# A change to a kernel

A Trainium2 kernel in raw Bass. Each change is traced through the code before it is run; then its result is given, and at the end why.

## The inputs

From the reference program:

~~~python
D_MODEL = 1024
BATCH = 1
SEQ = 256
DEPTH = 1
DEC_BATCH = 8
DEC_SEQ = 8
PAST_LEN = 2048
PAGE_SIZE = 128
N_META = 16
D_MIX = D_MODEL
C_A = D_MIX // 2
HEAD_A = 64
H_A = C_A // HEAD_A
C_B = D_MIX - C_A
CONV_W = 31
D_DECAY_LORA = 64
D_AAA_LORA = 64
D_GATE_LORA = 128
SHIFT_COLS = 3 * C_A + D_DECAY_LORA + D_AAA_LORA + D_GATE_LORA
IN_COLS = SHIFT_COLS + 2 * C_B
N_EXPERTS = 32
TOP_K = 4
D_FF = D_MODEL
SWIGLU_LIMIT = 7.0
SWIGLU_ALPHA = 1.702
MOE_BLOCK = 128
RMS_EPS = 1e-5
LN_EPS = 1e-5
GN_EPS = 64e-5
kernel_name = "rwkv7_conformer_conv_moe_hybrid_step"
~~~

The reference program's inputs, by name, type and shape:

~~~text
x_prompt: float32 [1, 256, 1024]
x_sample: float32 [8, 8, 1024]
state_wkv: float32 [1, 8, 8, 64, 64]
state_shift: float32 [1, 8, 1792]
state_conv: float32 [1, 8, 30, 512]
meta_tokens: float32 [16, 1024]
norm_mix: float32 [1, 1024]
w_in: float32 [1, 1024, 2816]
tshift_mu: float32 [1, 1792]
decay_w0: float32 [1, 512]
decay_w2: float32 [1, 64, 512]
iclr_a0: float32 [1, 512]
iclr_a2: float32 [1, 64, 512]
gate_g2: float32 [1, 128, 512]
k_k: float32 [1, 512]
k_a: float32 [1, 512]
r_k: float32 [1, 8, 64]
lnx_w: float32 [1, 512]
lnx_b: float32 [1, 512]
glu_b: float32 [1, 1024]
dw_weight: float32 [1, 31, 512]
dw_bias: float32 [1, 512]
conv_ln_w: float32 [1, 512]
conv_ln_b: float32 [1, 512]
w_out: float32 [1, 1024, 1024]
norm_ffn: float32 [1, 1024]
w_router: float32 [1, 1024, 32]
b_router: float32 [1, 32]
w_gate: float32 [1, 32, 1024, 1024]
b_gate: float32 [1, 32, 1024]
w_up: float32 [1, 32, 1024, 1024]
b_up: float32 [1, 32, 1024]
w_down: float32 [1, 32, 1024, 1024]
b_down: float32 [1, 32, 1024]
norm_final: float32 [1024]
~~~

## The kernel

This version passes the check below. Parts that the changes do not touch are left out, as marked.

~~~python
from contextlib import ExitStack
import concourse.bass as bass
from concourse import mybir
ALU = mybir.AluOpType
ACT = mybir.ActivationFunctionType
AX = mybir.AxisListType
F32 = mybir.dt.float32
BF16 = mybir.dt.bfloat16
I32 = mybir.dt.int32
U32 = mybir.dt.uint32
P = 128
DM = 1024
KC = DM // P
# ... lines 14 to 17 left out
NT = NPR + NSA
TILES = [(0, 128), (128, 128), (256, NT - 256)]
# ... lines 20 to 26 left out
NE, TOPK = 32, 4
LIMIT, ALPHA = 7.0, 1.702
# ... lines 29 to 32 left out
UNITS_IN = 11
UNITS_OUT = 4
UPRE = UNITS_IN + UNITS_OUT
UPAIR = 24
C = 64
NOVER = 20
NBLK = NE + NOVER + 2
PAIRS, OPAIRS = NE // 2, NOVER // 2
OUT_ORDER = [2, 3, 0, 1]
# ... lines 42 to 46 left out
def build(nc, a):
    ctx = ExitStack()
    with ctx:
        stage_sems = []
        def sem(name):
            return ctx.enter_context(nc.semaphore(name))
# ... lines 53 to 59 left out
        bank = ctx.enter_context(nc.psum_tensor("bank", [P, 8, 512], F32))
        ring = ctx.enter_context(nc.sbuf_tensor("ring", [P, RING, UNIT], F32))
        arena_words = 36800
        arena = ctx.enter_context(nc.sbuf_tensor("arena", [P, arena_words], F32))
        cursor = [0]
        def shaped(v, *shape):
            if len(shape) == 2:
                return v.rearrange("p (a b) -> p a b", b=shape[1])
            if len(shape) == 3:
                return v.rearrange("p (a b c) -> p a b c", b=shape[1], c=shape[2])
            return v
        def take(*shape, dt=F32):
            n = 1
            for d in shape:
                n *= d
            words = (n + 1) // 2 if dt == BF16 else n
            v = arena[:, cursor[0]:cursor[0] + words]
            cursor[0] += words
            assert cursor[0] <= arena_words, (cursor[0], arena_words)
            if dt != F32:
                v = v.bitcast(dt)
            return shaped(v, *shape)
        def b3(ap, n):
            return ap.unsqueeze(2).broadcast_to([ap.shape[0], ap.shape[1], n])
        def b2(ap, n):
            return ap.unsqueeze(1).broadcast_to([ap.shape[0], n, ap.shape[1]])
        ident = take(P)
        ones = take(P)
# ... lines 88 to 95 left out
        tribf = take(P, dt=BF16)
        onesbf = take(P, dt=BF16)
        vecA = take(80)
        vecW = take(CW * 4)
# ... lines 100 to 106 stand in the diff
        gates = take(3, NE)
        blockbase = take(NBLK)
        blocktab = take(NBLK + 2, dt=I32)
        Zc = take(NPAIR, HD)
        ZBD = take(NPAIR, P)
        mixer_start = cursor[0]
# ... lines 113 to 119 left out
        unit_used = sem("unit_used")
# ... lines 121 to 124 left out
        def load_unit(sp, t):
            if t >= RING:
                sp.wait_ge(unit_used, t - RING + 1)
# ... lines 128 to 131 left out
            else:
                u = OUT_ORDER[t - UNITS_IN]
                src = a["w_out"][0].rearrange("(c p) n -> p c n", p=P)[:, 2 * u:2 * u + 2, :]
                sp.dma_start(slot(t, DM), src).then_inc(unit_landed[t % RING], 16)
        def wait_unit(eng, t):
            eng.wait_ge(unit_landed[t % RING], 16 * (t // RING + 1))
# ... lines 138 to 141 left out
        def chain(eng, s):
            n = [0]
            def link(ins):
                n[0] += 1
                ins.then_inc(s, 1)
                eng.wait_ge(s, n[0])
            return link
        cursor[0] = mixer_end
# ... lines 150 to 165 left out
        icol, irow, ixor, itmp, rowm = [yi[:, P * i:P * i + P].bitcast(I32) for i in range(5)]
# ... lines 167 to 197 left out
        x_turned = lsem("x_turned")
# ... lines 199 to 235 left out
        with nc.Block() as block:
# ... lines 237 to 301 left out
            def _(act):
# ... lines 303 to 334 left out
                for n, cb in enumerate(order):
                    wait_proj(act, n)
                    src = bank[:, n % 4, 0:NT]
                    if cb >= NBA:
                        j = cb - NBA
                        if j < 4:
                            if j >= 2:
                                act.wait_ge(u_ready, j - 1)
                            nc.scalar.activation(uval[:, j % 2, :], src, ACT.Identity,
                                                 bias=vecA[:, V_GLU + j:V_GLU + j + 1]).then_inc(uv_ready, 1)
                        else:
                            if j >= 6:
                                act.wait_ge(u_ready, j - 5)
                            nc.scalar.activation(usig[:, j % 2, :], src, ACT.Sigmoid,
                                                 bias=vecA[:, V_GLU + j:V_GLU + j + 1]).then_inc(uv_ready, 1)
# ... lines 350 to 365 left out
                for j in range(4):
                    act.wait_ge(lora_w, j + 1)
                    nc.scalar.activation(ldT[:, j, :], bank[:, j, 0:NT], ACT.Sigmoid,
                                         bias=vecA[:, V_W0 + j:V_W0 + j + 1]).then_inc(decay_sig, 1)
                for j in range(4):
                    act.wait_ge(lora_a, j + 1)
                    nc.scalar.activation(bT[:, j, :], bank[:, 4 + j, 0:NT], ACT.Sigmoid,
                                         bias=vecA[:, V_A0 + j:V_A0 + j + 1]).then_inc(rate_sig, 1)
# ... lines 374 to 393 left out
            def _(pe):
# ... lines 395 to 448 left out
                nc.tensor.transpose(bank[0:NBA * (1 + NSEQ), 0, 0:P], lastc[:, :], ident).then_inc(last_turned, 1)
# ... lines 450 to 470 left out
            def _(dve):
# ... lines 472 to 482 left out
                V.tensor_copy(slot_iota, icol[:, 0:C])
                V.tensor_copy(exp_iota, icol[:, 0:NE])
                link(V.tensor_scalar(rowm, irow, 63, None, ALU.bitwise_and))
                link(V.tensor_scalar(itmp, ixor, 63, None, ALU.bitwise_and))
                for l in range(7):
                    last = V.tensor_scalar(geq[:, l, :], itmp[:, 0:C], float(2 ** l), None, ALU.is_ge)
                V.tensor_tensor(strict[:, 0, :], rowm[:, 0:C], icol[:, 0:C], ALU.is_lt)
                V.tensor_tensor(incl[:, 0, :], rowm[:, 0:C], icol[:, 0:C], ALU.is_le)
# ... lines 491 to 496 stand in the diff
                link(V.tensor_scalar(itmp, rowm, 3, None, ALU.logical_shift_right))
                link(V.tensor_tensor(seqrow, itmp[:, 0:NSEQ], icol[:, 0:NSEQ], ALU.is_equal))
                dve.wait_ge(x_in, 16 * 5)
                for i, (t0, n) in enumerate(TILES):
                    link(V.tensor_tensor_reduce(out=junk[0:n, :], in0=xt[0:n, i, :], in1=xt[0:n, i, :], scale=1.0,
                                                scalar=0.0, op0=ALU.mult, op1=ALU.add,
                                                accum_out=small[0:n, 8 + i:9 + i]))
                    V.tensor_scalar(small[0:n, i:i + 1], small[0:n, 8 + i:9 + i], 1.0 / DM, RMS_EPS,
# ... lines 505 to 511 left out
                for i, (t0, n) in enumerate(TILES):
                    for hb in range(2):
                        dve.wait_ge(x_turned, 2 * i + hb + 1)
# ... lines 515 to 520 left out
                def conv_steps():
                    for tap in range(CW):
                        for j in range(4):
                            w = vecW[:, 4 * tap + j:4 * tap + j + 1]
                            if tap == 0:
                                dve.wait_ge(u_ready, j + 1)
                                bias = vecA[:, V_DWB + j:V_DWB + j + 1]
# ... lines 528 to 556 left out
                for j in range(4):
                    last = V.tensor_scalar(kkT[:, j, :], kT[:, j, :], vecA[:, V_KK + j:V_KK + j + 1], None, ALU.mult)
# ... lines 559 to 567 left out
                for j in range(4):
                    last = V.tensor_scalar(tmpA[:, j, :], bT[:, j, :], vecA[:, V_KA + j:V_KA + j + 1],
# ... lines 570 to 573 left out
                for j in range(4):
                    last = V.scalar_tensor_tensor(tmpA[:, j, :], rT[:, j, :], vecA[:, V_RK + j:V_RK + j + 1],
# ... lines 576 to 581 left out
        cursor[0] = mixer_end
# ... lines 583 to 623 left out
        S = {n: lsem("scan_" + n) for n in names}
# ... lines 625 to 632 left out
        def scan_block(g):
# ... lines 634 to 636 left out
            with nc.Block() as block:
                @block.gpsimd
                def _(pool):
                    T = nc.gpsimd
# ... lines 641 to 647 left out
                    for q, c in enumerate(pair):
                        b, ts = bufs[q], CHUNKS[c]
                        for i in range(2):
                            last = T.tensor_copy(diag(b["VBD"], i), half(vT, i)[:, :, ts:ts + C])
                        last.then_inc(S["vbd_ready"], 1)
                    for q, c in enumerate(pair):
                        b, ts = bufs[q], CHUNKS[c]
                        pool.wait_ge(S["eml_ready"], c + 1)
                        for i in range(2):
                            last = T.tensor_tensor(diag(b["BtBD"], i), half(bT, i)[:, :, ts:ts + C],
# ... lines 658 to 660 left out
                        for i in range(2):
                            last = T.tensor_copy(diag(b["KqBD"], i), half(b["KqR"][:, :, 0, :], i))
                        last.then_inc(S["kqbd_ready"], 1)
                    for q, c in enumerate(pair):
                        b = bufs[q]
                        pool.wait_ge(S["vtok_ready"], c + 1)
                        for i in range(2):
                            last = T.tensor_copy(half(b["Vc"], i), diag(b["Vtok"], i))
                        last.then_inc(S["vc_ready"], 1)
                    for q, c in enumerate(pair):
# ... lines 671 to 680 left out
                        for i in range(2):
                            last = T.tensor_copy(diag(b["UnBD"], i), half(b["Un"], i))
                        last.then_inc(S["unbd_ready"], 1)
                        if c < 5:
                            pool.wait_ge(S["z_ready"], c + 1)
                            pool.wait_ge(S["y_done"], c + 1)
                            for i in range(2):
                                last = T.tensor_copy(diag(ZBD, i), half(Zc, i))
# ... lines 689 to 907 left out
                def _(dve):
                    V = nc.vector
                    dve.wait_ge(S["zeroed"], 1)
                    for q, c in enumerate(pair):
# ... lines 912 to 916 left out
                        for i in range(2):
                            last = V.tensor_tensor(diag(b["KtBD"], i), half(kT, i)[:, :, ts:ts + C],
# ... lines 919 to 929 left out
                    for q, c in enumerate(pair):
# ... lines 931 to 948 left out
                        V.tensor_tensor(b["X"], b["AbT"], b2(level0, NPAIR), ALU.mult).then_inc(S["pick_ready"], 1)
# ... lines 950 to 952 left out
                    for l, q in plan[g]:
                        b, m = bufs[q], number[(g, l, q)]
                        dve.wait_ge(S["tnt_done"], m + 1)
                        V.tensor_tensor(b["tmp"], shaped(bk(q, 1)[:, 0:NPAIR * C], NPAIR, C),
                                        b2(level[:, l, :], NPAIR), ALU.mult).then_inc(S["scan_step"], 1)
                        dve.wait_ge(S["scan_step"], m + 1)
                        V.tensor_tensor(b["T"], b["T"], b["tmp"], ALU.subtract).then_inc(S["t_ready"], 1)
                    for q, c in enumerate(pair):
# ... lines 961 to 974 left out
                        else:
# ... lines 976 to 979 left out
                            for j in range(NPAIR):
                                V.tensor_tensor(shaped(Ux[:, j, :], NSEQ, HD), b2(b["Un"][:, j, :], NSEQ),
                                                b3(seqrow, HD), ALU.mult).then_inc(S["ux_ready"], 1)
                            dve.wait_ge(S["y_done"], 6)
# ... lines 984 to 986 left out
                            for j, bi in enumerate((0, 3, 2, 1)):
                                dve.wait_ge(S["zs_done"], j + 1)
                                zn = shaped(zso[:, j, :], NSEQ, HD)
                                for i in range(2):
                                    last = V.tensor_tensor(
                                        half(zn, i), half(shaped(bk(q, bi), NSEQ, HD), i),
                                        zs[64 * i:64 * i + 64, :, j, 64 * i:64 * i + 64], ALU.add)
                                last.then_inc(S["state_sum"], 1)
                                dve.wait_ge(S["state_sum"], 6 + j)
                                V.tensor_tensor(zn, zn, b3(b["eL"][:, j, SL - 1:C:SL], HD), ALU.mult)\
                                    .then_inc(S["zso_ready"], 1)
        for g in range(3):
            scan_block(g)
        next_stage()
# ... lines 1001 to 1020 stand in the diff
        zsq = shaped(flat[:, 0:4 * NT], 4, NT)
        zvar = shaped(flat[:, 4 * NT:5 * NT], NT)
        ysq = shaped(flat[:, 6144:6144 + 4 * NT], 4, NT)
        h2T = shaped(flat[:, 0:KC * NT], KC, NT)
        at = [KC * NT]
# ... lines 1026 to 1049 left out
        cnt, extra, incA, incB, exc, sel, selt = [bit(NE) for _ in range(7)]
        ovf = bit(4)
        dg = bit(2, NOVER)
        step_n = [0]
        F = {n: lsem("f_" + n) for n in [
            "acc_in", "brows_in", "wr_in", "gffn_in", "gfin_in",
            "zmean_done", "ymean_done", "z_centered", "y_centered", "zvar_done", "yvar_done", "zvar_ready",
# ... lines 1057 to 1072 stand in the diff
            sp.wait_ge(unit_used, it * UPAIR + (UPRE + n - RING + 1))
            sp.dma_start(slot(UPRE + n, DM), src).then_inc(unit_landed[(UPRE + n) % RING], 16)
# ... lines 1075 to 1082 stand in the diff
                with eng.If(n_over > (it - PAIRS) * 2):
                    body(it)
        with nc.Block() as block:
            @block.sync
            def _(sp):
                sp.dma_start(acc[0:META, 0, :], a["meta_tokens"]).then_inc(F["acc_in"], 16)
                sp.dma_start(acc[META:P, 0, :], a["x_prompt"][0, 0:P - META, :]).then_inc(F["acc_in"], 16)
                sp.dma_start(acc[:, 1, :], a["x_prompt"][0, P - META:2 * P - META, :]).then_inc(F["acc_in"], 16)
                sp.dma_start(acc[0:META, 2, :], a["x_prompt"][0, 2 * P - META:SEQ, :]).then_inc(F["acc_in"], 16)
                sp.dma_start(acc[META:META + NSA, 2, :],
                             a["x_sample"].rearrange("s t d -> (s t) d")).then_inc(F["acc_in"], 16)
                sp.dma_start(wr, a["w_router"][0].rearrange("(p c) e -> p c e", c=KC)).then_inc(F["wr_in"], 16)
                sp.dma_start(brow[0:1, :], a["b_router"]).then_inc(F["wr_in"], 16)
                sp.dma_start(gffn, a["norm_ffn"][0].rearrange("(p c) -> p c", c=KC)).then_inc(F["gffn_in"], 16)
                for i, nm in enumerate(("b_gate", "b_up", "b_down")):
                    sp.dma_start(brows[0:NE, i, :], a[nm][0]).then_inc(F["brows_in"], 16)
# ... lines 1099 to 1105 left out
                def body(it):
                    es = [sp.value_load(blocktab[0:1, bass.ds(it * 2 + h, 1)], min_val=0, max_val=NE - 1)
# ... lines 1108 to 1110 left out
                sp.wait_ge(F["tab_ready"], 1)
                over_pairs(sp, body)
                for i in range(3):
                    sp.wait_ge(F["fin_ready"], i + 1)
                    if i == 0:
                        sp.dma_start(a["y_prompt"][0, 0:P - META, :], acc[META:P, 0, :]).then_inc(out_stored, 16)
# ... lines 1117 to 1126 left out
            def _(pool):
                T = nc.gpsimd
                T.memset(rankm, -1.0)
                T.memset(gates, 0.0).then_inc(F["rank_copied"], 1)
                pool.wait_ge(F["z_centered"], 4)
# ... lines 1132 to 1137 stand in the diff
                for n in range(9):
                    act.wait_ge(F["st_turned"], n + 1)
                    dst = sout[0:C, 4 * n:4 * n + 4, :] if n < 8 else zpT[0:C, :, :]
                    A.copy(dst, shaped(bank[0:C, 6 + n % 2, :], 4, P)).then_inc(F["st_copied"], 1)
                act.wait_ge(F["st_copied"], 9)
# ... lines 1143 to 1147 left out
                              zpT[0:C, :, :].rearrange("v j (h k) -> v (j h) k", h=2)).then_inc(out_stored, 16)
                act.wait_ge(F["zvar_ready"], 1)
                A.activation(zvar, zvar, ACT.Sqrt).then_inc(F["zroot_ready"], 1)
                act.wait_ge(F["yvar_ready"], 4)
# ... lines 1152 to 1162 stand in the diff
                        .then_inc(F["rms_ready"], 1)
                for i, (t0, n) in enumerate(TILES):
# ... lines 1165 to 1182 stand in the diff
                over_pairs(act, body)
                for i, (t0, n) in enumerate(TILES):
                    act.wait_ge(F["fin_ms"], i + 1)
                    A.activation(small[0:n, 36 + i:37 + i], small[0:n, 32 + i:33 + i], ACT.Sqrt)\
                        .then_inc(F["fin_root"], 1)
            @block.tensor
            def _(pe):
# ... lines 1190 to 1196 left out
                for n in range(9):
                    if n >= 2:
                        pe.wait_ge(F["st_copied"], n - 1)
                    for q in range(4):
                        src = zso[:, n // 2, C * (4 * (n % 2) + q):C * (4 * (n % 2) + q) + C] if n < 8 \
                            else Zc[:, q, :]
                        mm = M.transpose(bank[0:C, 6 + n % 2, q * P:q * P + P], src, ident)
                    mm.then_inc(F["st_turned"], 1)
                pe.wait_ge(F["z_centered"], 5)
                for j in range(4):
                    mm = M.matmul(bank[:, 5, 0:NT], ones, zsq[:, j, :], start=(j == 0), stop=(j == 3))
                mm.then_inc(F["zvar_done"], 1)
                pe.wait_ge(F["y_centered"], 5)
# ... lines 1210 to 1223 stand in the diff
                    wait_unit(pe, t)
                    w = slot(t, DM)
                    if u == 2:
                        pe.wait_ge(F["yT_ready"], 1)
                    if u == 0:
                        pe.wait_ge(F["yvar_ready"], 4)
                    for c in range(2):
                        cc = 2 * OUT_ORDER[u] + c
# ... lines 1232 to 1237 left out
                    mm.then_inc(unit_used, 1)
                for i, (t0, n) in enumerate(TILES):
# ... lines 1240 to 1242 left out
                    for hb in range(2):
                        if i >= 1:
                            pe.wait_ge(F["h2T_ready"], 2 * i - 1 + hb)
# ... lines 1246 to 1264 left out
                for i, (t0, n) in enumerate(TILES):
                    mm = M.matmul(bank[:, 3, NE * 3:NE * 4], onesbf[0:n, :], maskbf[0:n, i, :],
                                  start=(i == 0), stop=(i == 2))
                mm.then_inc(F["rank_done"], 1)
# ... lines 1269 to 1335 stand in the diff
                over_pairs(pe, body)
            @block.vector
            def _(dve):
                V = nc.vector
                link = chain(dve, F["dstep"])
# ... lines 1341 to 1366 left out
                for j in range(4):
                    last = V.tensor_scalar(yT[:, j, :], yT[:, j, :], vecA[:, V_LW + j:V_LW + j + 1],
# ... lines 1369 to 1373 left out
                dve.wait_ge(unit_used, UPRE)
                for i, (t0, n) in enumerate(TILES):
                    for hb in range(2):
                        o = acc[0:n, i, 512 * hb:512 * hb + 512]
# ... lines 1378 to 1384 stand in the diff
                                    ALU.mult, ALU.add).then_inc(F["ms_ready"], 1)
                for i, (t0, n) in enumerate(TILES):
                    dve.wait_ge(F["rms_ready"], i + 1)
                    link(V.reciprocal(small[0:n, 28 + i:29 + i], small[0:n, 20 + i:21 + i]))
                    V.tensor_scalar(hp[0:n, i, :].rearrange("t (c p) -> t c p", c=KC),
                                    acc[0:n, i, :].rearrange("t (p c) -> t c p", c=KC),
                                    small[0:n, 28 + i:29 + i], None, ALU.mult).then_inc(F["hp_ready"], 1)
                dve.wait_ge(F["gffn_in"], 16)
                for i, (t0, n) in enumerate(TILES):
                    for hb in range(2):
                        dve.wait_ge(F["h2_turned"], 2 * i + hb + 1)
                        V.tensor_tensor(h2T[:, 4 * hb:4 * hb + 4, t0:t0 + n],
                                        shaped(bank[:, hb, :], 4, P)[:, :, 0:n],
                                        b3(gffn[:, 4 * hb:4 * hb + 4], n), ALU.mult).then_inc(F["h2T_ready"], 1)
                dve.wait_ge(F["logits_done"], 1)
                dve.wait_ge(F["rank_copied"], 1)
# ... lines 1401 to 1407 left out
                for i, (t0, n) in enumerate(TILES):
# ... lines 1409 to 1419 left out
                    last = V.tensor_copy(maskbf[0:n, i, :], mask[0:n, i, :])
                last.then_inc(F["mask_ready"], 1)
# ... lines 1422 to 1452 left out
                V.tensor_copy(blocktab[:, 0:NE], exp_iota)
                V.memset(blockbase[:, 0:NE], 0.0)
                V.memset(blockbase[:, NE + NOVER:NBLK], 8192.0)
                V.memset(blocktab[:, NE + NOVER:NBLK], 0)
                V.tensor_copy(blocktab[:, NBLK:NBLK + 1], src[:, NE - 1:NE])
                dve.wait_ge(F["tab_done"], 1)
# ... lines 1459 to 1551 stand in the diff
                dve.wait_ge(F["gfin_in"], 16)
                for i, (t0, n) in enumerate(TILES):
                    link(V.tensor_tensor_reduce(out=hp[0:n, i, :], in0=acc[0:n, i, :], in1=acc[0:n, i, :], scale=1.0,
                                                scalar=0.0, op0=ALU.mult, op1=ALU.add,
                                                accum_out=small[0:n, 40 + i:41 + i]))
                    V.tensor_scalar(small[0:n, 32 + i:33 + i], small[0:n, 40 + i:41 + i], 1.0 / DM, RMS_EPS,
                                    ALU.mult, ALU.add).then_inc(F["fin_ms"], 1)
                for i, (t0, n) in enumerate(TILES):
                    dve.wait_ge(F["fin_root"], i + 1)
                    link(V.reciprocal(small[0:n, 44 + i:45 + i], small[0:n, 36 + i:37 + i]))
                    V.scalar_tensor_tensor(acc[0:n, i, :], acc[0:n, i, :], small[0:n, 44 + i:45 + i], gfin[0:n, :],
                                           ALU.mult, ALU.mult).then_inc(F["fin_ready"], 1)
# ... lines 1564 to 1585 left out
~~~

## The check

Each version is built for the chip and then run in the instruction-level simulator with its race detector on. The run must end, and the outputs must be finite and agree with the reference within bounds. A version can fail by a data race, a semaphore race, a deadlock, NaN or inf, wrong values, a read of memory that it has not written, or a refusal by the build. The simulator fills memory that was never written with NaN and refuses most reads of bytes that still belong to an earlier tile.

## Change 1, to the kernel above

~~~diff
--- before.py
+++ after.py
@@ -100,7 +100,8 @@
         vecS = take(NSEQ * NBA)
         slot_iota = take(C)
         exp_iota = take(NE)
-        biasT = take(3, KC, NE)
+        bias3 = take(3, DM, dt=BF16)
+        expert_row = take(NE)
         gffn = take(KC)
         small = take(64)
         rankm = take(3, NE)
@@ -491,6 +492,8 @@
                 V.tensor_scalar(row16[:, 0:1], rowm[:, 0:1], 16.0, None, ALU.is_lt)
                 link(V.memset(row16[:, 1:2], 1.0))
                 link(V.tensor_tensor(level[:, :, :], geq[:, 0:6, :], geq[:, 1:7, :], ALU.subtract))
+                link(V.tensor_scalar(itmp, irow, NE - 1, None, ALU.bitwise_and))
+                V.tensor_tensor(expert_row, itmp[:, 0:NE], icol[:, 0:NE], ALU.is_equal)
                 link(V.tensor_scalar(geq[:, 3, :], geq[:, 3, :], -1.0, 1.0, ALU.mult, ALU.add))
                 V.tensor_tensor(strict[:, 1, :], strict[:, 0, :], geq[:, 3, :], ALU.mult)
                 V.tensor_tensor(incl[:, 1, :], incl[:, 0, :], geq[:, 3, :], ALU.mult)
@@ -1001,20 +1004,26 @@
         cursor[0] = mixer_end
         acc = take(3, DM)
         hp = take(3, DM)
-        xT = take(2, KC, C)
+        gfin = take(DM)
         brows_at = cursor[0]
-        t1 = take(KC, C)
-        u1 = take(KC, C)
-        sg = take(KC, C)
-        act_ = take(2, KC, C)
-        yTm = take(KC, P)
-        ysm = take(DM)
-        Pm = take(3, P)
-        Pg = take(3, P)
+        xg = take(512)
+        xT = take(4, 2, C)
+        t1 = take(512)
+        u1 = take(512)
+        sg = take(512)
+        sw = take(512)
+        aT = take(4, 2, C)
+        ys = take(512)
+        brows = arena[:, brows_at:brows_at + 3 * DM].rearrange("p (w d) -> p w d", w=3)
+        bmid = take(3, DM, dt=BF16)
+        Pm = take(3, C)
+        Pg = take(3, 2, C)
         PgT = take(3, P)
-        rk = take(6)
-        gfin = take(DM)
-        brows = arena[:, brows_at:brows_at + 3 * DM].rearrange("p (w d) -> p w d", w=3)
+        rk = take(3)
+        esel = take(C, dt=BF16)
+        gjunk = arena[:, cursor[0]:cursor[0] + DM]
+        cursor[0] += DM
+        assert cursor[0] <= arena_words
         flat = arena[:, mixer_start:mixer_start + 8 * 4 * NT]
         sout = shaped(zsBD.rearrange("p a b -> p (a b)"), NSEQ * NPAIR, P)
         zpT = shaped(flat[:, 7488:8000], NPAIR, P)
@@ -1057,16 +1066,15 @@
             "zroot_ready", "yvar_ready", "yroot_ready", "z_affine", "z_sig", "zT_ready", "yT_ready", "dstep",
             "st_turned", "st_copied", "wout_done", "acc_ready", "ms_ready", "rms_ready", "hp_ready", "h2_turned",
             "h2T_ready", "logits_done", "ntop_ready", "eg_ready", "mask_ready", "rank_done", "diag_ready",
-            "tab_done", "tab_ready", "bias_turned", "bias_ready",
-            "p_ready", "pg_ready", "xg_done", "x_ready", "g_read", "u_read", "d_read", "t1_ready", "sg_ready",
-            "act_ready", "pgt_done", "pgt_ready", "ytm_ready", "ytr_done", "ysm_ready", "cmb_done", "cmb_read",
-            "mstep", "fin_ms", "fin_root", "fin_ready", "rank_copied"]}
+            "tab_done", "tab_ready", "bias_ready",
+            "p_ready", "pg_ready", "esel_ready", "xg_done", "xg_ready", "x_turned", "x_ready", "g_done", "u_done",
+            "t1_ready", "sg_ready", "act_ready", "a_turned", "aT_ready", "y_done", "ys_ready", "pgt_done",
+            "pgt_ready", "cmb_done", "cmb_read", "mstep", "pstep", "fin_ms", "fin_root", "fin_ready", "rank_copied"]}
         def gate_src(w, e, u):
             return w[0][bass.ds(e, 1)].rearrange("o (p c) n -> p (o c) n", c=KC)[:, 2 * u:2 * u + 2, :]
         def down_src(w, e, u):
             return w[0][bass.ds(e, 1)].rearrange("o (c p) n -> p (o c) n", p=P)[:, 2 * u:2 * u + 2, :]
-        UNITS = [(w, h, u) for w, h in (("w_gate", 0), ("w_up", 0), ("w_gate", 1), ("w_down", 0), ("w_up", 1),
-                                        ("w_down", 1)) for u in range(4)]
+        UNITS = [(w, h, u) for h in range(2) for w in ("w_gate", "w_up", "w_down") for u in range(4)]
         def load_expert_unit(sp, it, n, experts):
             w, h, u = UNITS[n]
             src = (down_src if w == "w_down" else gate_src)(a[w], experts[h], u)
@@ -1075,8 +1083,7 @@
         def wait_expert_unit(pe, it, n):
             t = UPRE + n
             pe.wait_ge(unit_landed[t % RING], it * (16 * UPAIR // RING) + 16 * (t // RING + 1))
-        def used_through(eng, it, n):
-            eng.wait_ge(unit_used, it * UPAIR + (UPRE + n))
+        CMB_BANKS = [6, 7, 0, 1, 6, 7]
         def over_pairs(eng, body, first=PAIRS):
             n_over = eng.value_load(blocktab[0:1, NBLK:NBLK + 1], min_val=0, max_val=NOVER)
             with eng.Fori(first, PAIRS + OPAIRS) as it:
@@ -1132,6 +1139,15 @@
                 T.tensor_tensor(zsq, zT, zT, ALU.mult).then_inc(F["z_centered"], 1)
                 pool.wait_ge(F["y_centered"], 4)
                 T.tensor_tensor(ysq, yT, yT, ALU.mult).then_inc(F["y_centered"], 1)
+                pool.wait_ge(F["brows_in"], 48)
+                pstep = chain(pool, F["pstep"])
+                pstep(T.tensor_copy(bias3[0:NE], brows[0:NE]))
+                pstep(T.tensor_tensor(brows[0:NE], brows[0:NE], bias3[0:NE], ALU.subtract))
+                pstep(T.tensor_copy(bmid[0:NE], brows[0:NE]))
+                pstep(T.tensor_tensor(brows[0:NE], brows[0:NE], bmid[0:NE], ALU.subtract))
+                pstep(T.tensor_copy(bias3[NE:2 * NE], bmid[0:NE]))
+                pstep(T.tensor_copy(bias3[2 * NE:3 * NE], brows[0:NE]))
+                nc.gpsimd.sem_inc(F["bias_ready"], 1)
             @block.scalar
             def _(act):
                 A = nc.scalar
@@ -1152,11 +1168,6 @@
                 A.activation(ysq, ysq, ACT.Sqrt).then_inc(F["yroot_ready"], 1)
                 act.wait_ge(F["z_affine"], 4)
                 A.activation(zsq, zT, ACT.Sigmoid).then_inc(F["z_sig"], 1)
-                act.wait_ge(F["bias_turned"], 1)
-                A.copy(biasT[:, 0:2, :, :].rearrange("p w c e -> p (w c e)"), bank[:, 6, :])\
-                    .then_inc(F["bias_ready"], 1)
-                A.copy(biasT[:, 2:3, :, :].rearrange("p w c e -> p (w c e)"), bank[:, 7, 0:KC * NE])\
-                    .then_inc(F["bias_ready"], 1)
                 for i, (t0, n) in enumerate(TILES):
                     act.wait_ge(F["ms_ready"], i + 1)
                     A.activation(small[0:n, 20 + i:21 + i], small[0:n, 16 + i:17 + i], ACT.Sqrt)\
@@ -1165,18 +1176,22 @@
                     act.wait_ge(F["ntop_ready"], i + 1)
                     A.activation(eg[0:n, i, :], top[0:n, i, 0:TOPK], ACT.Exp, bias=ntop[0:n, i:i + 1],
                                  accum_out=esum[0:n, i:i + 1]).then_inc(F["eg_ready"], 1)
-                def sigmoid(it, h):
-                    act.wait_ge(F["t1_ready"], it * 2 + (h + 1))
+                def block_of(n):
+                    act.wait_ge(F["t1_ready"], n + 1)
                     A.activation(sg, t1, ACT.Sigmoid, scale=ALPHA).then_inc(F["sg_ready"], 1)
+                    act.wait_ge(F["xg_done"], n + 2)
+                    A.copy(xg, bank[:, 3, :]).then_inc(F["xg_ready"], 1)
+                    act.wait_ge(F["a_turned"], n + 1)
+                    A.copy(aT.rearrange("p m h s -> p (m h s)"), bank[:, 4, :]).then_inc(F["aT_ready"], 1)
+                    act.wait_ge(F["y_done"], n + 1)
+                    A.copy(ys, bank[:, 2, :]).then_inc(F["ys_ready"], 1)
+                    act.wait_ge(F["pgt_done"], n + 1)
+                    A.copy(PgT.rearrange("p i t -> p (i t)")[:, 0:NT], bank[:, 4, 0:NT]).then_inc(F["pgt_ready"], 1)
                 def body(it):
-                    sigmoid(it, 0)
-                    sigmoid(it, 1)
-                    act.wait_ge(F["pgt_done"], it + 1)
-                    act.wait_ge(F["cmb_done"], it * 6 + 1)
-                    A.copy(PgT.rearrange("p i t -> p (i t)")[:, 0:NT], bank[:, 6, 0:NT]).then_inc(F["pgt_ready"], 1)
-                    for b in range(2):
-                        act.wait_ge(F["ytr_done"], it * 2 + (b + 2))
-                        A.copy(ysm[:, 512 * b:512 * b + 512], bank[:, 4 + b, :]).then_inc(F["ysm_ready"], 1)
+                    for h in range(2):
+                        block_of(it * 2 + h)
+                act.wait_ge(F["xg_done"], 1)
+                A.copy(xg, bank[:, 3, :]).then_inc(F["xg_ready"], 1)
                 with act.Fori(0, PAIRS) as it:
                     body(it)
                 act.wait_ge(F["tab_ready"], 1)
@@ -1210,14 +1225,6 @@
                 for j in range(4):
                     M.matmul(bank[:, j, 0:NT], headones, ysq[:, j, :], start=True, stop=True)\
                         .then_inc(F["yvar_done"], 1)
-                pe.wait_ge(F["brows_in"], 48)
-                pe.wait_ge(F["st_copied"], 9)
-                for w in range(3):
-                    for c in range(KC):
-                        o = (w % 2) * KC * NE + c * NE
-                        mm = M.transpose(bank[:, 6 + w // 2, o:o + NE], brows[0:NE, w, c * P:c * P + P],
-                                         ident[0:NE, 0:NE])
-                mm.then_inc(F["bias_turned"], 1)
                 pe.wait_ge(F["zT_ready"], 1)
                 for u in range(UNITS_OUT):
                     t = UNITS_IN + u
@@ -1269,67 +1276,66 @@
                 pe.wait_ge(F["diag_ready"], 1)
                 M.matmul(bank[:, 2, 0:2 * NOVER], ones[0:NOVER, :], dg[0:NOVER, :, :].rearrange("p a b -> p (a b)"),
                          start=True, stop=True).then_inc(F["tab_done"], 1)
-                def gather(it, h, first=False):
-                    if h == 0:
-                        pe.wait_ge(F["p_ready"], it + 1)
-                    o = bank[:, 7 * h, :]
-                    for c in range(KC):
-                        for i, (t0, n) in enumerate(TILES):
-                            mm = M.matmul(o[:, c * C:c * C + C], hp[0:n, i, c * P:c * P + P],
-                                          Pm[0:n, i, C * h:C * h + C], start=(i == 0), stop=(i == 2))
+                def gather(n):
+                    pe.wait_ge(F["p_ready"], n + 1)
+                    for i, (t0, m) in enumerate(TILES):
+                        for hb in range(2):
+                            mm = M.matmul(bank[64 * hb:64 * hb + 64, 3, :], Pm[0:m, i, :],
+                                          hp[0:m, i, 512 * hb:512 * hb + 512], start=(i == 0), stop=(i == 2))
                     mm.then_inc(F["xg_done"], 1)
-                def product(it, first, o, rhs):
+                def turn_x(n):
+                    pe.wait_ge(F["xg_ready"], n + 1)
+                    for m in range(4):
+                        mm = M.transpose(bank[:, 5, m * P:m * P + P], xg[:, m * P:m * P + P], ident)
+                    mm.then_inc(F["x_turned"], 1)
+                def product(it, first, b, tokens, w3):
                     for u in range(4):
                         wait_expert_unit(pe, it, first + u)
                         w = slot(UPRE + first + u, DM)
                         for c in range(2):
-                            for m in range(KC):
-                                mm = M.matmul(o[:, m * C:m * C + C], w[:, c, m * P:m * P + P], rhs[:, 2 * u + c, :],
-                                              start=(u == 0 and c == 0 and m == 0),
-                                              stop=(u == 3 and c == 1 and m == KC - 1), skip_group_check=True)
+                            cc = 2 * u + c
+                            for hb in range(2):
+                                mm = M.matmul(bank[64 * hb:64 * hb + 64, b, :], tokens[:, cc % 4, cc // 4, :],
+                                              w[:, c, 512 * hb:512 * hb + 512], start=(cc == 0), stop=False)
                         mm.then_inc(unit_used, 1)
+                    for hb in range(2):
+                        mm = M.matmul(bank[64 * hb:64 * hb + 64, b, :], esel[0:3 * NE, :],
+                                      bias3[0:3 * NE, w3, 512 * hb:512 * hb + 512], start=False, stop=True)
+                    return mm
+                def block_of(it, h):
+                    n = it * 2 + h
+                    pe.wait_ge(F["x_ready"], n + 1)
+                    pe.wait_ge(F["esel_ready"], n + 1)
+                    pe.wait_ge(F["cmb_read"], n * 6 + 2)
+                    product(it, 12 * h, 0, xT, 0).then_inc(F["g_done"], 1)
+                    product(it, 12 * h + 4, 1, xT, 1).then_inc(F["u_done"], 1)
+                    gather(n + 1)
+                    pe.wait_ge(F["act_ready"], n + 1)
+                    for m in range(4):
+                        mm = M.transpose(bank[:, 4, m * P:m * P + P], sw[:, m * P:m * P + P], ident)
+                    mm.then_inc(F["a_turned"], 1)
+                    turn_x(n + 1)
+                    pe.wait_ge(F["aT_ready"], n + 1)
+                    product(it, 12 * h + 8, 2, aT, 2).then_inc(F["y_done"], 1)
+                    pe.wait_ge(F["pg_ready"], n + 1)
+                    for i, (t0, m) in enumerate(TILES):
+                        mm = M.transpose(bank[:, 4, i * P:i * P + m], Pg[0:m, i, :, :], ident[0:m, 0:m])
+                    mm.then_inc(F["pgt_done"], 1)
+                    pe.wait_ge(F["ys_ready"], n + 1)
+                    pe.wait_ge(F["pgt_ready"], n + 1)
+                    for i, (t0, m) in enumerate(TILES):
+                        if i == 0:
+                            pe.wait_ge(F["cmb_read"], n * 6 + 4)
+                        if i == 2:
+                            pe.wait_ge(F["cmb_read"], n * 6 + 6)
+                        for hb in range(2):
+                            M.matmul(bank[0:m, CMB_BANKS[2 * i + hb], :], PgT[64 * hb:64 * hb + 64, i, 0:m],
+                                     ys[64 * hb:64 * hb + 64, :], start=True, stop=True).then_inc(F["cmb_done"], 1)
                 def body(it):
-                    pe.wait_ge(F["x_ready"], it * 2 + 2)
-                    pe.wait_ge(F["g_read"], it * 2 + 1)
-                    product(it, 0, bank[:, 1, :], xT[:, 0])
-                    pe.wait_ge(F["u_read"], it * 2 + 1)
-                    product(it, 4, bank[:, 2, :], xT[:, 0])
-                    pe.wait_ge(F["g_read"], it * 2 + 2)
-                    product(it, 8, bank[:, 1, :], xT[:, 1])
-                    pe.wait_ge(F["act_ready"], it * 2 + 1)
-                    pe.wait_ge(F["d_read"], it * 2 + 1)
-                    product(it, 12, bank[:, 3, :], act_[:, 0])
-                    pe.wait_ge(F["u_read"], it * 2 + 2)
-                    product(it, 16, bank[:, 2, :], xT[:, 1])
-                    pe.wait_ge(F["pg_ready"], it + 1)
-                    pe.wait_ge(F["cmb_read"], it * 6 + 2)
-                    for i, (t0, n) in enumerate(TILES):
-                        mm = M.transpose(bank[:, 6, i * P:i * P + n], Pg[0:n, i, :], ident[0:n, 0:n])
-                    mm.then_inc(F["pgt_done"], 1)
-                    gather(it + 1, 0)
-                    gather(it + 1, 1)
-                    pe.wait_ge(F["act_ready"], it * 2 + 2)
-                    pe.wait_ge(F["d_read"], it * 2 + 2)
-                    product(it, 20, bank[:, 3, :], act_[:, 1])
-                    pe.wait_ge(F["ytm_ready"], it * 2 + 2)
-                    pe.wait_ge(F["ysm_ready"], it * 2 + 1)
-                    for b in range(2):
-                        for c in range(4):
-                            mm = M.transpose(bank[:, 4 + b, c * P:c * P + P], yTm[:, 4 * b + c, :], ident)
-                        mm.then_inc(F["ytr_done"], 1)
-                    pe.wait_ge(F["pgt_ready"], it + 1)
-                    pe.wait_ge(F["x_ready"], it * 2 + 4)
-                    for hb in range(2):
-                        pe.wait_ge(F["ysm_ready"], it * 2 + (hb + 2))
-                        for i, (t0, n) in enumerate(TILES):
-                            k = 3 * hb + i
-                            pe.wait_ge(F["cmb_read"], it * 6 + (k + 1))
-                            M.matmul(bank[0:n, 6 + k % 2, :], PgT[:, i, 0:n], ysm[:, 512 * hb:512 * hb + 512],
-                                     start=True, stop=True).then_inc(F["cmb_done"], 1)
-                pe.sem_inc(F["cmb_done"], 1)
-                pe.sem_inc(F["ytr_done"], 1)
-                gather(0, 0)
-                gather(0, 1)
+                    for h in range(2):
+                        block_of(it, h)
+                gather(0)
+                turn_x(0)
                 with pe.Fori(0, PAIRS) as it:
                     body(it)
                 pe.wait_ge(F["tab_ready"], 1)
@@ -1378,7 +1384,7 @@
                         V.tensor_tensor(o, o, bank[0:n, 2 * i + hb, :], ALU.add).then_inc(F["acc_ready"], 1)
                 for i, (t0, n) in enumerate(TILES):
                     dve.wait_ge(F["acc_ready"], 2 * i + 2)
-                    link(V.tensor_tensor_reduce(out=ysm[0:n, :], in0=acc[0:n, i, :], in1=acc[0:n, i, :], scale=1.0,
+                    link(V.tensor_tensor_reduce(out=gjunk[0:n, :], in0=acc[0:n, i, :], in1=acc[0:n, i, :], scale=1.0,
                                                 scalar=0.0, op0=ALU.mult, op1=ALU.add,
                                                 accum_out=small[0:n, 24 + i:25 + i]))
                     V.tensor_scalar(small[0:n, 16 + i:17 + i], small[0:n, 24 + i:25 + i], 1.0 / DM, RMS_EPS,
@@ -1459,93 +1465,67 @@
                 V.tensor_copy(blocktab[:, NE:NE + NOVER], bank[:, 2, 0:NOVER])
                 V.tensor_copy(blockbase[:, NE:NE + NOVER], bank[:, 2, NOVER:2 * NOVER]).then_inc(F["tab_ready"], 1)
                 dve.wait_ge(F["tab_ready"], 1)
-                def experts_of(it):
-                    return [dve.value_load(blocktab[0:1, bass.ds(it * 2 + h, 1)], min_val=0, max_val=NE - 1)
-                            for h in range(2)]
-                def make_p(it, es, stepped):
-                    for h in range(2):
-                        stepped(V.tensor_scalar(rk[:, 3 * h:3 * h + 3], rankm[:, :, bass.ds(es[h], 1)],
-                                                blockbase[:, bass.ds(it * 2 + h, 1)], None, ALU.subtract))
-                        for i, (t0, n) in enumerate(TILES):
-                            last = V.tensor_scalar(Pm[0:n, i, C * h:C * h + C], slot_iota[0:n, :],
-                                                   rk[0:n, 3 * h + i:3 * h + i + 1], None, ALU.is_equal)
+                def expert_of(n):
+                    return dve.value_load(blocktab[0:1, bass.ds(n, 1)], min_val=0, max_val=NE - 1)
+                def make_p(n, e, stepped):
+                    stepped(V.tensor_scalar(rk, rankm[:, :, bass.ds(e, 1)], blockbase[:, bass.ds(n, 1)], None,
+                                            ALU.subtract))
+                    for i, (t0, m) in enumerate(TILES):
+                        last = V.tensor_scalar(Pm[0:m, i, :], slot_iota[0:m, :], rk[0:m, i:i + 1], None,
+                                               ALU.is_equal)
                     last.then_inc(F["p_ready"], 1)
-                def make_pg(es):
-                    for h in range(2):
-                        for i, (t0, n) in enumerate(TILES):
-                            last = V.tensor_scalar(Pg[0:n, i, C * h:C * h + C], slot_iota[0:n, :],
-                                                   rk[0:n, 3 * h + i:3 * h + i + 1],
-                                                   gates[0:n, i, bass.ds(es[h], 1)], ALU.is_equal, ALU.mult)
+                def make_pg(e):
+                    for i, (t0, m) in enumerate(TILES):
+                        last = V.tensor_scalar(Pg[0:m, i], b2(slot_iota[0:m, :], 2), rk[0:m, i:i + 1],
+                                               gates[0:m, i, bass.ds(e, 1)], ALU.is_equal, ALU.mult)
                     last.then_inc(F["pg_ready"], 1)
-                def take_x(it, h):
-                    dve.wait_ge(F["xg_done"], it * 2 + (h + 1))
-                    V.tensor_tensor(xT[:, h], shaped(bank[:, 7 * h, :], KC, C), b3(gffn, C), ALU.mult)\
-                        .then_inc(F["x_ready"], 1)
+                    V.tensor_scalar(esel[0:3 * NE, :], ones[0:3 * NE, 0:C], expert_row[0:3 * NE, bass.ds(e, 1)], None,
+                                    ALU.mult).then_inc(F["esel_ready"], 1)
+                def take_x(n):
+                    dve.wait_ge(F["x_turned"], n + 1)
+                    g = gffn.rearrange("p (h m) -> p m h", h=2)
+                    V.tensor_tensor(xT, bank[:, 5, :].rearrange("p (m h s) -> p m h s", m=4, h=2),
+                                    g.unsqueeze(3).broadcast_to([P, 4, 2, C]), ALU.mult).then_inc(F["x_ready"], 1)
+                def block_of(n, e_next, stepped):
+                    dve.wait_ge(F["xg_done"], n + 1)
+                    dve.wait_ge(F["esel_ready"], n + 1)
+                    make_p(n + 1, e_next, stepped)
+                    dve.wait_ge(F["g_done"], n + 1)
+                    V.tensor_scalar(t1, bank[:, 0, :], LIMIT, None, ALU.min).then_inc(F["t1_ready"], 1)
+                    dve.wait_ge(F["u_done"], n + 1)
+                    stepped(V.tensor_scalar(u1, bank[:, 1, :], LIMIT, -LIMIT, ALU.min, ALU.max))
+                    stepped(V.scalar_tensor_tensor(u1, u1, 1.0, t1, ALU.add, ALU.mult))
+                    dve.wait_ge(F["sg_ready"], n + 1)
+                    V.tensor_tensor(sw, u1, sg, ALU.mult).then_inc(F["act_ready"], 1)
+                    take_x(n + 1)
+                    dve.wait_ge(F["pgt_done"], n + 1)
+                    make_pg(e_next)
+                    for i, (t0, m) in enumerate(TILES):
+                        for hb in range(2):
+                            k = 2 * i + hb
+                            dve.wait_ge(F["cmb_done"], n * 6 + (k + 1))
+                            o = acc[0:m, i, 512 * hb:512 * hb + 512]
+                            V.tensor_tensor(o, o, bank[0:m, CMB_BANKS[k], :], ALU.add).then_inc(F["cmb_read"], 1)
                 STEPS = 6
                 def body(it):
                     n = [0]
                     def stepped(ins):
                         n[0] += 1
                         ins.then_inc(F["mstep"], 1)
-                        dve.wait_ge(F["mstep"], it * STEPS + (2 + n[0]))
-                    es, es_next = experts_of(it), experts_of(it + 1)
-                    def bias(w, h):
-                        return biasT[:, w, :, bass.ds(es[h], 1)].broadcast_to([P, KC, C])
-                    def gate(h, through):
-                        used_through(dve, it, through)
-                        g = V.tensor_tensor(t1, shaped(bank[:, 1, :], KC, C), bias(0, h), ALU.add)
-                        g.then_inc(F["g_read"], 1)
-                        dve.wait_ge(F["g_read"], it * 2 + (h + 2))
-                        V.tensor_scalar(t1, t1, LIMIT, None, ALU.min).then_inc(F["t1_ready"], 1)
-                    def up(h, through):
-                        used_through(dve, it, through)
-                        V.tensor_tensor(u1, shaped(bank[:, 2, :], KC, C), bias(1, h), ALU.add)\
-                            .then_inc(F["u_read"], 1)
-                        dve.wait_ge(F["u_read"], it * 2 + (h + 2))
-                        stepped(V.tensor_scalar(u1, u1, LIMIT, -LIMIT, ALU.min, ALU.max))
-                        stepped(V.scalar_tensor_tensor(u1, u1, 1.0, t1, ALU.add, ALU.mult))
-                        dve.wait_ge(F["sg_ready"], it * 2 + (h + 1))
-                        V.tensor_tensor(act_[:, h], u1, sg, ALU.mult).then_inc(F["act_ready"], 1)
-                    def down(h, through):
-                        used_through(dve, it, through)
-                        if h == 0:
-                            dve.wait_ge(F["ytr_done"], it * 2 + 1)
-                        V.tensor_tensor(yTm[:, :, C * h:C * h + C], shaped(bank[:, 3, :], KC, C), bias(2, h),
-                                        ALU.add).then_inc(F["ytm_ready"], 1)
-                        dve.wait_ge(F["ytm_ready"], it * 2 + (h + 1))
-                        dve.sem_inc(F["d_read"], 1)
-                    gate(0, 4)
-                    dve.wait_ge(F["xg_done"], it * 2 + 2)
-                    make_p(it + 1, es_next, stepped)
-                    up(0, 8)
-                    gate(1, 12)
-                    down(0, 16)
-                    up(1, 20)
-                    take_x(it + 1, 0)
-                    take_x(it + 1, 1)
-                    dve.wait_ge(F["pgt_done"], it + 1)
-                    make_pg(es_next)
-                    down(1, 24)
-                    for hb in range(2):
-                        for i, (t0, m) in enumerate(TILES):
-                            k = 3 * hb + i
-                            dve.wait_ge(F["cmb_done"], it * 6 + (k + 2))
-                            o = acc[0:m, i, 512 * hb:512 * hb + 512]
-                            V.tensor_tensor(o, o, bank[0:m, 6 + k % 2, :], ALU.add).then_inc(F["cmb_read"], 1)
+                        dve.wait_ge(F["mstep"], it * STEPS + (1 + n[0]))
+                    es = [expert_of(it * 2 + 1), expert_of(it * 2 + 2)]
+                    for h in range(2):
+                        block_of(it * 2 + h, es[h], stepped)
                     assert n[0] == STEPS
-                for nm, k in (("g_read", 1), ("u_read", 1), ("d_read", 1), ("cmb_read", 2), ("ysm_ready", 1)):
-                    dve.sem_inc(F[nm], k)
-                first = [0]
+                dve.sem_inc(F["cmb_read"], 4)
                 def stepped0(ins):
-                    first[0] += 1
                     ins.then_inc(F["mstep"], 1)
-                    dve.wait_ge(F["mstep"], first[0])
-                dve.wait_ge(F["bias_ready"], 2)
-                es0 = experts_of(0)
-                make_p(0, es0, stepped0)
-                make_pg(es0)
-                take_x(0, 0)
-                take_x(0, 1)
+                    dve.wait_ge(F["mstep"], 1)
+                dve.wait_ge(F["bias_ready"], 1)
+                e0 = expert_of(0)
+                make_p(0, e0, stepped0)
+                make_pg(e0)
+                take_x(0)
                 with dve.Fori(0, PAIRS) as it:
                     body(it)
                 over_pairs(dve, body)
~~~

### Trace

1. The hunks in order.
- `biasT` becomes `bias3` (bf16, 3×1024) plus `expert_row` (32).
- DVE prelude: `itmp = irow & 31`, then `expert_row` from `itmp` and `icol`.
- Arena after `mixer_end`: `gfin` moves up; new `xg, xT, t1, u1, sg, sw, aT, ys` (512 words each); `brows` overlays the first six; new `bmid, esel, gjunk`; `Pm` (3×64), `Pg` (3×2×64).
- Semaphore names swapped; `UNITS` reordered per expert; `used_through` removed; `CMB_BANKS = [6, 7, 0, 1, 6, 7]`.
- Pool splits `brows` into three bf16 parts and raises `bias_ready`.
- ACT: bias copies removed; `block_of` copies banks 3, 4, 2, 4.
- PE: bias transposes removed with the waits `brows_in >= 48` and `st_copied >= 9`; new `gather` (bank 3), `turn_x` (bank 5), `product` (banks 0, 1, 2), combine.
- DVE: `gjunk` replaces `ysm`; new `make_p`, `make_pg`, `take_x`, `block_of`.

2. DVE prelude. `link(V.tensor_scalar(itmp, irow, NE - 1, ...))` overwrites `itmp`, last read by the seven `geq` compares. Two linked instructions stand between them, so that write is ordered. The new `V.tensor_tensor(expert_row, itmp[:, 0:NE], ...)` has no increment, but the next line is a `link`, whose wait precedes the later write `link(V.tensor_scalar(itmp, rowm, 3, ...))`. The rewrite of `itmp` therefore follows a completed later instruction on the same FIFO queue.

3. Space. Old MoE words: acc, hp 6144; xT 1024; t1, u1, sg 1536; act_ 1024; yTm 1024; ysm 1024; Pm, Pg, PgT 1152; rk 6; gfin 1024; total 13958. New: 6144 + 1024 + 4096 + bmid 1536 + 192 + 384 + 384 + 3 + 32 + 1024 = 14819. The permanent part grows by 1536 + 32 − 768 = 800 words. The value of `mixer_end` and the peak of other stages are in lines left out, so no total can be formed.

4. Pool split. Each step waits on `pstep`, so the copy `bias3[NE:2 * NE] <- bmid[0:NE]` is ordered. Partitions 0–95 of `bias3` are written, and PE reads exactly `bias3[0:3 * NE]`. `brows` is 3072 words, covering `xg` to `sw`. The first writer there is ACT's `xg` copy: `bias_ready` → DVE `make_p(0)` → `p_ready` → `gather(0)` → `xg_done` → ACT. That chain puts all Pool reads first.

5. Removed `st_copied >= 9` on PE. Banks 6 and 7 are next written by the combine. ACT itself waits `st_copied >= 9` before its `rms_ready` increments, which lead to `hp_ready` and PE. The state copies are finished well before trip 0.

6. Counters. `STEPS = 6`: three `stepped` per block, two blocks, start value 1; the assert holds. `xg_done`: `gather(0)` gives 1, block n gives n+2, as ACT waits. `x_ready`: `take_x(0)` gives 1, block n gives n+2. The last block n = 51 reads `blocktab[52]`, inside `NBLK = 54` and zeroed by the memset. No wait lacks its increment.

7. Accumulation in `product`. `hb` picks partitions 0–63 or 64–127 of one bank; each half has its own `start=(cc == 0)`. These are different quadrants, so neither `start` clears the other's bits. The bias matmul ends each group with both operands bf16 from partition 0.

8. Bank 4 and `aT`, `sw`. Do the `sw` transposes of block n meet ACT's `PgT` copy of n−1? PE waited `pgt_ready >= n` before the previous combine. The `Pg` transposes follow `aT_ready >= n + 1`, so the `aT` copy has left bank 4. `sw` of block n+1 follows `cmb_done` of block n, later than those transposes.

9. `esel`. DVE `make_pg(e_next)` in block n waits `pgt_done >= n + 1`; the `Pg` transposes come after the down product's bias matmul, and matmuls complete in program order. The wait closes both `esel` and `Pg`. `Pm` is covered by `xg_done >= n + 1`, and `rk` by `esel_ready >= n + 1`.

10. `cmb_read` by hand. It starts at 4; the read k of block n raises it to 4 + 6n + k + 1. 
- Products of block n write banks 0, 1 after `n * 6 + 2`: for n = 1 the value 8 means reads k = 0..3 of block 0 are done, which are banks 6, 7, 0, 1.
- `i == 0` waits `n * 6 + 4`: for n = 1, 10 means all six reads of block 0.
- `i == 2` waits `n * 6 + 6`: for n = 0, 6 means k = 0, 1 of this block, freeing banks 6, 7.
- `i == 1` writes banks 0, 1 with no wait, but `act_ready >= n + 1` came after DVE's reads of both for `t1` and `u1`.
All four hold for n = 51 by the same arithmetic.

11. Combine values. The matmul for `hb` takes K partitions `64 * hb` onward of `PgT` and `ys`; `Pg` is duplicated over `h`, so both halves hold the slots, and `ys` half hb holds columns 512·hb onward. The two row tiles of one i write different banks. Do different row tiles share a bank? Bank 6 is used by k = 0, 4 (hb 0), bank 7 by k = 1, 5 (hb 1), bank 0 by hb 0, bank 1 by hb 1.

12. `PgT` copy. The source layout: `M.transpose(bank[:, 4, i * P:i * P + m], ...)` writes columns 0–127, 128–255, 256 to 256+m = NT. The copy of `0:NT` reads exactly these. Is `PgT` overwritten while the combine of n−1 reads it? ACT waits `pgt_done >= n + 1`, issued after those matmuls on PE. `ys` likewise follows `y_done >= n + 1`.

13. Banks 3, 5, 2 at the start. `gather(0)` writes bank 3 after `p_ready`, which DVE raises after its rank reads and `tab_ready`. `gather(n + 1)` must follow ACT's `xg` copy n: PE waited `xg_ready >= n + 1` in `turn_x(n)`. ACT's copy n+1 overwrites `xg` after `xg_done >= n + 2`, later than `turn_x(n)` on PE. `turn_x(n + 1)` writes bank 5 after `x_ready >= n + 1`. `take_x(n + 1)` overwrites `xT` after `x_turned >= n + 2`, later than the gate and up products. Bank 2 of block n follows the `ys_ready` wait of n−1.

14. `t1`, `sg`. DVE writes `t1` for n+1 after its wait `sg_ready >= n + 1`, so the sigmoid read is done. ACT writes `sg` after `t1_ready`, later than the `sw` read in DVE order. Layouts: `xT[:, cc % 4, cc // 4]` is chunk cc of `hp`'s (c p) order, matching `gate_src` and `g`; `aT` matches `down_src`'s (c p).

15. Weighing. No printed line shows an unordered pair, a stuck wait or a wrong index. The open points are the 800-word growth of the permanent arena and what the moved `gfin`, `brows` and `gjunk` overlay, both decided in lines left out. The riskiest new access is the unwaited write of banks 0, 1 at `i == 1`, closed by `pe.wait_ge(F["act_ready"], n + 1)`. The forecast is a pass.

Verdict before the run: it passes the check (chance of passing: 57 in 100).

### Result

The version passed the check.

## Why change 1 passed

A near version failed with a data race:

~~~text
RaceCondition: Single-core race (core 0)
WRITE(arena) without proper synchronization with prior op READ(arena) which is DVE instruction #681, but this WRITE is only synchronized with DVE instructions through #680.
[cut]
~~~

From that version to this one:

~~~diff
--- before.py
+++ after.py
@@ -1489,4 +1489,5 @@
                 def block_of(n, e_next, stepped):
                     dve.wait_ge(F["xg_done"], n + 1)
+                    dve.wait_ge(F["esel_ready"], n + 1)
                     make_p(n + 1, e_next, stepped)
                     dve.wait_ge(F["g_done"], n + 1)
~~~

The exposed place is `rk`, one 3-word buffer that DVE both writes and reads. `make_p(n + 1, ...)` overwrites it, while the three `Pg` instructions of the preceding `make_pg` read `rk[0:m, i:i + 1]`. The wait `xg_done >= n + 1` traces back through `gather(n)` to `p_ready`, so it covers DVE only up to the last `Pm` write. The `Pg` reads come after that. The gap is open at n = 0. In later blocks the chain from `cmb_read` through PE's wait at `i == 2` to `cmb_done` already covers those reads. `dve.wait_ge(F["esel_ready"], n + 1)` closes the gap, because `esel_ready` is raised by the instruction issued right after those reads.

The near version lacks only this line. Its message fits: synchronized through #680, likely the last `Pm` write with `p_ready`, and unordered against #681, likely the first `Pg` read of `rk`. The message names only `arena`, but the `rk` write is the only write whose ordering this line changes, since DVE waits on `mstep` directly after it.

The rule comes from the message: a write needs proper synchronization with an earlier read, and here the message puts the read on DVE and the diff puts the write there too. The Trainium skill (VectorE: DVE Perf Modes) measures a same-engine read-after-write hazard. It does not say whether this write-after-read harms a chip (not run).

Before the change, `gate(0, 4)` protected `make_p` through DVE's wait on its own `g_read` increment. The change removed that wait.

The trace in hindsight. Step 9 decided it with the clause "`rk` by `esel_ready >= n + 1`". The totals 13958, 14819 and 800 and the `cmb_read` values 8, 10 and 6 recount correctly. Step 15 named the writes to banks 0 and 1 at `i == 1` as the riskiest access, whereas the near failure lay at `rk`. Step 5 (PE's wait on `hp_ready`, the next writer of banks 6 and 7) and step 13 (DVE's rank reads of bank 3) rested on left-out lines. The pass settles, for the build and simulator, the 800-word growth and the overlays of `gfin`, `brows` and `gjunk`.

To carry over. When a rewrite of a raw Bass loop removes an engine's waits on its own semaphores, check each scratch buffer that this engine reads and then rewrites. Unless an explicit drain stands between, a wait must reach the increment of the last read or of a later compute instruction of that engine, and a chain through another engine covers only the instructions up to the increment it started from.
